# A change to a kernel

A Trainium2 kernel in raw Bass. Each change is traced through the code before it is run; then its result is given, and at the end why.

## The inputs

From the reference program:

~~~python
D_MODEL = 1024
BATCH = 1
SEQ = 512
DEPTH = 1
CHUNK = 64
N_PREV_CHUNKS = 8
HEAD_DIM = 64
N_HEADS_A = 8
REL_CLIP = 128
N_HEADS_B = 8
N_KV_B = 2
N_IDX_HEADS = 8
IDX_DIM = 64
TOPK_MAX = 256
Q_BLOCK = 128
ROPE_THETA = 500000.0
ROT_DIM = HEAD_DIM // 4
D_FF = 2816
EPS = 1e-6
WIDTH_A = N_HEADS_A * HEAD_DIM
WIDTH_B = N_HEADS_B * HEAD_DIM
WIDTH_KV_B = N_KV_B * HEAD_DIM
SPLIT_SIZES = (WIDTH_A, WIDTH_A, WIDTH_A,
               WIDTH_B, WIDTH_KV_B, WIDTH_KV_B,
               N_IDX_HEADS * IDX_DIM, IDX_DIM,
               N_IDX_HEADS,
               D_MODEL, D_MODEL)
D_IN = sum(SPLIT_SIZES)
N_MIXERS = 2
SB_HEADS = 16
SB_HEAD_DIM = D_MODEL // SB_HEADS
LRU_WIDTH = D_MODEL
LRU_BLOCKS = 16
LRU_BLOCK_W = LRU_WIDTH // LRU_BLOCKS
LRU_C = 8.0
CONV_W = 4
NORM_EPS = 1e-6
_drawn_inputs = setup_inputs
def setup_inputs(seed=0):
    out = dict(first_inputs(seed))
    for name, value in second_inputs(seed + 1).items():
        if name != "x":
            out[name + "_2"] = value
    return out
def setup_inputs(seed=0):
    import zlib
    import numpy as np
    out = dict(_drawn_inputs(seed))
    spreads = {}
    factors = {'n1_g': 4.362,
     'n2_g': 4.548,
     'rel_bias': 4.402,
     'n3_g': 6.512,
     'l0_ff1_norm_2': 6.249,
     'l0_mix_norm_2': 4.459,
     'l0_sb_q_norm_2': 8.0,
     'l0_sb_k_norm_2': 8.0,
     'l0_ff2_norm_2': 8.0}
    for name, (base, spread) in spreads.items():
        noise = np.random.default_rng([zlib.crc32(name.encode()), seed]).standard_normal(out[name].shape)
        drawn = base * np.exp(spread * noise) if base else spread * noise
        out[name] = __import__('jax').numpy.asarray(drawn.astype(out[name].dtype))
    for name, factor in factors.items():
        out[name] = (out[name] * factor).astype(out[name].dtype)
    return out
~~~

## The kernel

This version passes the check below. Parts that the changes do not touch are left out, as marked.

~~~python
from contextlib import ExitStack
import numpy as np
import concourse.bass as bass
from concourse import mybir
F32, F32R, BF16 = mybir.dt.float32, mybir.dt.float32r, mybir.dt.bfloat16
ACT, ALU = mybir.ActivationFunctionType, mybir.AluOpType
P = 128
TOK = 512
D = 1024
DT = D // P
FT = 2816 // P
QT = TOK // P
HD = 64
HEADS = 8
SB_HEADS = 16
# ... lines 16 to 21 left out
UK = 8
# ... lines 23 to 25 left out
PAIRS = SB_HEADS // 2
# ... lines 27 to 44 left out
KI, QI, KB, VB, QB, QA, KA, VA = range(8)
PROJ = [(KI, 0)] + [(QI, t) for t in range(4)] + [(what, t) for t in range(4) for what in (QA, KA, VA)] + [
    (KB, 0), (VB, 0), (QB, 0), (QB, 1), (QB, 2), (QB, 3)]
PROJ_ALONE = 8
ROPE = [n for n, (what, _) in enumerate(PROJ) if what in (KI, QI, KB, QB)]
VALUES = [n for n, (what, _) in enumerate(PROJ) if what in (VA, VB)]
QUERY = (QI, QB, QA)
STORED = {KI: 0, QI: 1, QA: 5, KA: 9, VA: 13, KB: 17, VB: 18, QB: 19}
AGAIN = (U_GATE + NSLOT - 1) // NSLOT * NSLOT
STREAM = [(0, 0), (1, 0)]
for _t in range(PAIRS - 1):
    STREAM += [(0, _t + 1), (1, _t + 1), (2, _t)]
STREAM += [(2, PAIRS - 1)]
LEAD = 3 * UK + 6
OUT_AT = [24, 25, 26, 27, 28, 30, 31, 32]
OUT_BANK = [6, 7, 6, 7, 3, 0, 5, 2]
OUT_FIRST = [6, 6, 6, 7]
AT_AGAIN = 29
# ... lines 63 to 71 stand in the diff
INDEX_AT = [place for place in ((3, 4), (4, 2), (5, 0), (5, 5), (6, 3), (7, 2)) for _ in range(2)]
ROUNDS = TOPK // 8
TOP_EACH = 2
STEPS = [(0, i, c) for c in range(4) for i in range(QT)] + [(1, i, c) for i in range(QT) for c in range(4)]
HALF = len(STEPS) // 2
HEADS_OF = [[(2 * c, 2 * c + 1) for c in range(4)], [(c, 4 + (c ^ 1)) for c in range(4)]]
GROUPS = 2 * QT
LAST_STEP = len(STEPS) + 1
BETWEEN = len(PROJ) - PROJ_ALONE + 2 * DT
def filled(t):
    first = (len(PROJ) - PROJ_ALONE) * UK
    if t < 0:
        return 0
    if t < 2 * HALF:
        return first * (t + 1) // (2 * HALF)
    return first + 2 * DT * UK * (t + 1 - 2 * HALF) // (2 * (LAST_STEP + 1 - HALF))
STARTS = [next(t for t in range(2 * LAST_STEP + 2) if filled(t) > UK * n) for n in range(BETWEEN)]
ENDS = [next(t for t in range(2 * LAST_STEP + 2) if filled(t) >= UK * (n + 1)) for n in range(BETWEEN)]
def turned_in(m):
    first = [PROJ_ALONE - 1] if m == 0 else []
    return first + [PROJ_ALONE + n for n in range(len(PROJ) - PROJ_ALONE)
# ... lines 93 to 100 left out
def build(nc, ctx, weights, consts, consts_b, ropes, rel, gain_cols, head_gains, x, out):
# ... lines 102 to 126 left out
    ident, mean_all = (const[:, n, :] for n in range(2))
    mean_head_r = place("const_r", [P, P], F32R)
    region = (fixed[0] + 511) // 512 * 512
    at = [region]
    h_hi = place("h_hi", [P, FT, TOK], F32R, at)
    h_lo = place("h_lo", [P, FT, TOK], F32R, at)
    scratch = place("scratch", [P, 7, TOK], F32, at)
    at = [region]
# ... lines 135 to 137 left out
    at = [region]
    qa = place("qa", [P, 2, TOK], F32, at)
    ka = place("ka", [P, 2, TOK], F32, at)
    va = place("va", [P, 2, QT, P], F32, at)
# ... lines 142 to 145 left out
    vb = place("vb", [P, QT, P], F32, at)
    mask = [place(f"mask{i}", [P, P * (i + 1)], F32, at) for i in range(QT)]
    at = [region + 25 * TOK * 4]
# ... lines 149 to 156 left out
    p_all = place("p_all", [P, 2, QT, TOK], F32, [over_ob[0]])
    qi = place("qi", [P, 4, TOK], F32, over_ob)
    ki = place("ki", [P, TOK], F32, over_ob)
    at = [region]
    gates = place("gates", [P, 2 * DT, TOK], F32, at)
    at = [region + 12 * TOK * 4]
# ... lines 163 to 166 left out
    wide = [P * (i + 1) for i in range(QT)]
    col = [wide[3] + wide[2], wide[3] + wide[2] + wide[0], wide[3], 0]
    long = [TOK - P * j for j in range(QT)]
    row = [0, long[0], long[0] + long[1] + long[3], long[0] + long[1]]
    turned = 3 * TOK
    SBW = sum(wide)
    at = [region]
    sb_q = [place(f"sb_q_{part}", [P, TOK], F32R, at) for part in ("hi", "lo")]
    sb_k = [place(f"sb_k_{part}", [P, TOK], F32R, at) for part in ("hi", "lo")]
    q_both = [place(f"q_both_{a}", [P, TOK], F32R, at) for a in range(2)]
    k_twice = [[place(f"k_{part}_twice_{a}", [P, TOK], F32R, at) for part in ("hi", "lo")] for a in range(2)]
    sb_v = place("sb_v", [P, QT, P], F32, at)
    so_hi = place("so_hi", [P, DT, TOK], F32R, at)
    so_lo = place("so_lo", [P, DT, TOK], F32R, at)
    sb_e = place("sb_e", [P, SBW], F32, at)
    sb_s = place("sb_s", [P, SBW], F32, at)
    sb_w = [place(f"sb_w_{a}", [P, SBW], F32, at) for a in range(2)]
    goes_on = place("goes_on", [P, SBW], F32, at)
    qk_sq = [[place(f"q_sq_{part}", [P, TOK], F32R, at) for part in ("hi", "lo")]]
    assert at[0] <= region + 2 * FT * TOK * 4
    at = [region + 2 * FT * TOK * 4 + 2 * TOK * 4]
    qk_sq += [[place(f"k_sq_{part}", [P, TOK], F32R, at) for part in ("hi", "lo")]]
    PS = ctx.enter_context(nc.psum_tensor("ps", [P, 8, TOK], F32))
    ps_flat = PS[:, :, :].rearrange("p b n -> p (b n)")
    names = """hi_done lo_done half_hi_done half_lo_done unit_done consts_in to_round_in gains_in head_gains_in rope_in bias_in cols_ready
# ... lines 192 to 199 left out
        qk_made qk_sq_done qk_sq_hi qk_sq_split qk_ms qk_ln qk_inv qk_normed qk_hi qk_split sv_made sv_turned sv_copied goes_on_made
        z_done abs_done e_done l_done sp_done sums_done lw_done
        w_done w_turned w_copied sb_pv so_hi_done so_lo_done x_part again_done stored""".split()
    S = {name: ctx.enter_context(nc.semaphore(name)) for name in names}
    raw_landed = [ctx.enter_context(nc.semaphore(f"raw_landed{s}")) for s in range(NSLOT)]
    stacked = [ctx.enter_context(nc.semaphore(f"stacked{a}")) for a in range(2)]
    x_landed = [ctx.enter_context(nc.semaphore(f"x_landed{k}")) for k in range(DT)]
    def evacuated_1(n):
        what, t = PROJ[n]
        if n in ROPE:
            return S["rope_cosed"], ROPE.index(n) + 1
        if n in VALUES:
            return S["v_made"], VALUES.index(n) + 1
# ... lines 213 to 219 left out
    def evacuated_2(n):
        c, t = STREAM[n]
        return (S["sv_made"], t + 1) if c == 2 else (S["qk_made"], 2 * t + c + 1)
    block = ctx.enter_context(nc.Block())
    @block.sync
    def _(sp):
# ... lines 226 to 234 left out
        load(2, 2)
        sp.dma_start(const[:, :, :], consts[:, 0:2]).then_inc(S["consts_in"], 16)
        sp.dma_start(to_round[:, :], consts[:, 3]).then_inc(S["to_round_in"], 16)
        load(3, 3)
        sp.dma_start(head_gain[:, 0:2], head_gains).then_inc(S["head_gains_in"], 16)
        with sp.Fori(1, U_PROJ // NSLOT) as it:
            for s in range(NSLOT):
                load_next(it, s)
        for n, (what, t) in enumerate(PROJ):
            sp.wait_ge(S["lo_done"], U_PROJ + n + 1 - NSLOT)
            s = (U_PROJ + n) % NSLOT
            sp.dma_start(raw[s][:, :, :], weights[U_PROJ + STORED[what] + t]).then_inc(raw_landed[s], 16)
        for u in range(U_GATE, AGAIN):
            sp.wait_ge(S["lo_done"], u + 1 - NSLOT)
            load(u, u % NSLOT)
        with sp.Fori(AGAIN // NSLOT, U_QKV // NSLOT) as it:
            for s in range(NSLOT):
# ... lines 252 to 257 stand in the diff
                    sp.wait_ge(S["z_done"], 2 * t - 1 + a)
# ... lines 259 to 265 stand in the diff
        for u in range(U_QKV // NSLOT * NSLOT, U_FFN4):
            n, s = u - U_QKV, u % NSLOT
            if n == 7 or n in range(10, 10 + 3 * PAIRS - 3, 3):
                stack((n - 7) // 3)
            sp.wait_ge(S["lo_done"], u + 1 - NSLOT)
            if n < 0:
                load(u, s)
            elif n < QKV_UNITS:
                c, t = STREAM[n]
                sp.dma_start(raw[s][:, :, :], weights[U_QKV + 3 * t + c]).then_inc(raw_landed[s], 16)
            elif n == AT_AGAIN:
                sp.dma_start(raw[s][:, :, :].rearrange("p (u k) c -> p u k c", u=4),
                             weights[U_SBO:U_SBO + 4, :, 6:8, :].rearrange("u p k c -> p u k c"))\
                    .then_inc(raw_landed[s], 16)
            else:
                sp.dma_start(raw[s][:, :, :], weights[U_SBO + OUT_AT.index(n)]).then_inc(raw_landed[s], 16)
        with sp.Fori(U_FFN4 // NSLOT, UNITS // NSLOT) as it:
# ... lines 283 to 285 left out
        for n in range(DT - 1):
            sp.wait_ge(S["x_updated"], DT * FFN_RES[3] + n + 1)
            sp.dma_start(out[:, n, :], X[:, n, :]).then_inc(S["stored"], 16)
        for e in range(2):
            sp.wait_ge(S["x_updated"], DT * FFN_RES[3] + DT + e)
            half = slice(TOK // 2 * e, TOK // 2 * (e + 1))
            sp.dma_start(out[:, DT - 1, half], X[:, DT - 1, half]).then_inc(S["stored"], 16)
        sp.wait_ge(S["stored"], 16 * (DT + 1))
    @block.gpsimd
    def _(pool):
        def rest(turn, s):
            pool.wait_ge(S["hi_done"], NSLOT * turn + (s + 1))
            nc.gpsimd.tensor_tensor(w_lo[s][:, :, :], raw[s][:, :, :], w_hi[s][:, :, :].bitcast(F32),
                                    ALU.subtract).then_inc(S["lo_done"], 1)
        pool.wait_ge(S["lo_done"], NSLOT)
        with pool.Fori(1, U_QKV // NSLOT) as it:
            for s in range(NSLOT):
# ... lines 303 to 312 stand in the diff
                rest(it, s)
        for s in range(UNITS % NSLOT):
            rest(UNITS // NSLOT, s)
    @block.tensor
    def _(pe):
        def unit(u, s, outs, tiles, before=None, start=True, stop=True, part=None, half=False):
            k0, k1 = part or (0, len(tiles))
            if k0 == 0 and half:
                pe.wait_ge(S["half_lo_done"], 1)
            elif k0 == 0:
                pe.wait_ge(S["lo_done"], u + 1)
            for k in range(k0, k1):
                if half and k == UK // 2:
                    pe.wait_ge(S["lo_done"], u + 1)
                hi, lo = tiles[k]
                if before:
                    before(k)
# ... lines 330 to 352 left out
        def bank_left(residuals, bank):
            at = LAST_BANK.index(bank) if residuals == FFN_RES[3] else DT - 4 + bank
            pe.wait_ge(S["x_updated"], DT * (residuals - 1) + at + 1)
        def ffn_up(n):
# ... lines 357 to 375 left out
            else:
                unit(0, 0, [0] * UK, xn, first_unit_waits(FFN_INPUT[n], FFN_STAT[n]))
                unit(1, 1, [1] * UK, xn, half=True)
# ... lines 379 to 383 left out
        def residual(u0, kinds, tiles, ready, freed, freed0):
            def body(it):
                for j in range(4):
                    pe.wait_ge(freed, 4 * it + (freed0 + j - 3))
                    for c, (k0, k1) in enumerate(kinds):
                        n_u = 4 * len(kinds)
                        at_unit = j * len(kinds) + c
                        unit(n_u * it + (u0 + at_unit), (u0 + at_unit) % NSLOT, [j] * (k1 - k0), tiles[k0:k1],
                             (lambda k, k0=k0: ready(k0 + k)) if j == 0 else None,
# ... lines 393 to 395 left out
        def ffn_down(n):
            def ready(k):
# ... lines 398 to 403 left out
            residual(FFN_BASE[n] + UP_UNITS, DOWN,
                     [(h_hi[:, k, :], h_lo[:, k, :]) for k in range(FT)], ready, freed, freed0)
        def index_scores(p):
# ... lines 407 to 414 left out
            for a in range(2):
                rows = slice(HD * a, HD * a + HD)
                pe.matmul(PS[:, index_bank(p) + a, 0:P * (i + 1)], qi[rows, t, P * i:P * (i + 1)],
                          ki[rows, 0:P * (i + 1)], start=True, stop=True).then_inc(S["idx_done"], 1)
        def projection_1():
            order = [(n, k) for n in range(PROJ_ALONE) for k in range(UK)]
            order[UK - 1:UK + 1] = [(1, 0), (0, UK - 1)]
            for n, k in order:
# ... lines 423 to 429 left out
                if (n, k) == (2, 2):
                    pe.wait_ge(S["wi_made"], 1)
                    for i in range(QT):
                        last = pe.transpose(PS[:, 6, 8 * i:8 * i + 8],
                                            scratch[HD:HD + HEADS, 6, P * i:P * (i + 1)],
                                            ident[HD:HD + HEADS, HD:HD + HEADS])
# ... lines 436 to 439 left out
        def turn_values_1(n):
            v = VALUES.index(n)
            pe.wait_ge(S["v_made"], v + 1)
            for i in range(QT):
                last = pe.transpose(PS[:, 7, P * i:P * (i + 1)], v_flat[:, P * i:P * (i + 1)], ident)
# ... lines 445 to 454 left out
        def scores(m):
# ... lines 456 to 463 left out
            for a in range(2):
                rows = slice(HD * a, HD * a + HD)
# ... lines 466 to 468 left out
        def turn_weights(n):
            br, i, c = STEPS[n]
            for a in range(2):
# ... lines 472 to 474 left out
                for j in range(i + 1):
                    last = pe.transpose(PS[:, 6 + a, P * j:P * (j + 1)],
                                        scratch[:, 2 * (n % 2) + a, P * j:P * (j + 1)], ident)
                last.then_inc(S["p_turned"], 1)
        def weigh_branch_a(c):
# ... lines 480 to 483 left out
            for j in range(QT):
                for a in range(2):
                    d = slice(HD * a, HD * a + HD)
# ... lines 487 to 489 left out
        def weigh_values(n):
            br, i, c = STEPS[n]
            group, e = divmod(n, 4)
            if br == 0:
                if e == QT - 1:
# ... lines 495 to 501 left out
            for j in range(i + 1):
                for a in range(2):
                    h = HEADS_OF[br][c][a]
                    cols, to = slice(HD * a, HD * a + HD), slice(HD * (h % 2), HD * (h % 2) + HD)
# ... lines 506 to 509 left out
        def attention_1():
            pe.wait_ge(S["relu_done"], 2 * len(INDEX))
            for m in range(LAST_STEP + 1):
# ... lines 513 to 516 left out
                if 1 <= m <= len(STEPS):
                    for n in turned_in(m - 1):
                        pe.wait_ge(S["v_copied"], VALUES.index(n) + 1)
# ... lines 520 to 542 left out
        def project(k0, k1):
            order = [*range(k0, k1)]
            if k0 == 0:
                order[UK - 1:UK + 1] = [UK, UK - 1]
            for g in order:
                n, k = divmod(g, UK)
                if k == 0 and n >= 2:
                    pe.wait_ge(*evacuated_2(n - 2))
                unit(U_QKV + n, (U_QKV + n) % NSLOT, [6 + n % 2] * UK, xn,
                     first_unit_waits(T_FFN3, S_FFN3) if n == 0 else None, part=(k, k + 1))
        def head_mean_square(t, c):
            pe.wait_ge(S["qk_sq_split"], 2 * t + c + 1)
            if t == 0 and c == 0:
                pe.wait_ge(S["x_updated"], DT * (FFN_RES[2] + 1))
            if t >= 2 and c == 0:
                pe.wait_ge(S["w_copied"], 2 * t - 2)
            pe.matmul(PS[:, 3 + c, :], mean_head_r[:, :], qk_sq[c][0][:, :], start=True, stop=False)
            pe.matmul(PS[:, 3 + c, :], mean_head_r[:, :], qk_sq[c][1][:, :], start=False, stop=True)\
              .then_inc(S["qk_ms"], 1)
        def turn_values(t):
            pe.wait_ge(S["sv_made"], t + 1)
            pe.wait_ge(S["w_copied"], 2 * t + 1)
            for i in range(QT):
                last = pe.transpose(PS[:, 4, P * i:P * (i + 1)], scratch[:, 6, P * i:P * (i + 1)], ident)
            last.then_inc(S["sv_turned"], 1)
        def stick_scores(h):
            t, a = divmod(h, 2)
            pe.wait_ge(stacked[a], 16 * 6 * (t + 1))
            if h:
                pe.wait_ge(S["lw_done"], h)
            for i in (3, 2, 0, 1):
                for part in k_twice[a]:
                    last = pe.matmul(ps_flat[:, col[i]:col[i] + wide[i]], q_both[a][:, P * i:P * (i + 1)],
                                     part[:, 0:wide[i]], start=(i > 0 and part is k_twice[a][0]),
                                     stop=(part is k_twice[a][1]), skip_group_check=True)
            last.then_inc(S["z_done"], 1)
        def turn_sticks(h, base):
            t, odd = divmod(h, 2)
            pe.wait_ge(S["w_done"], h + 1)
            if h == SB_HEADS - 1:
                pe.wait_ge(S["lw_done"], h + 1)
            elif odd:
                pe.wait_ge(S["sv_copied"], t + 1)
            elif t + 1 < PAIRS:
                pe.wait_ge(S["qk_ln"], 2 * t + 4)
            if not odd and t:
                pe.wait_ge(S["so_lo_done"], t)
            if h:
                pe.wait_ge(S["w_copied"], h)
            for i in range(QT):
                for j in range(i + 1):
                    to = base + row[j] + P * (i - j)
                    last = pe.transpose(ps_flat[:, to:to + P], sb_s[:, col[i] + P * j:col[i] + P * (j + 1)], ident)
            last.then_inc(S["w_turned"], 1)
        def weigh(t):
            pe.wait_ge(S["w_copied"], 2 * t + 2)
# ... lines 599 to 603 left out
            for j in range(QT):
                for a in range(2):
                    d = slice(HD * a, HD * a + HD)
                    last = pe.matmul(PS[d, 5, P * j:TOK], sb_v[:, j, d], sb_w[a][:, row[j]:row[j] + long[j]],
                                     start=(j == 0), stop=True, skip_group_check=True)
            last.then_inc(S["sb_pv"], 1)
        so = [(so_hi[:, k, :], so_lo[:, k, :]) for k in range(DT)]
        def out_part(n, k0, k1):
            whole = OUT_FIRST[n] if n < 4 else DT
            unit(U_QKV + OUT_AT[n], (U_QKV + OUT_AT[n]) % NSLOT, [OUT_BANK[n]] * whole, so[:whole],
                 lambda k: pe.wait_ge(S["so_lo_done"], k + 1), part=(k0, k1))
# ... lines 615 to 628 left out
                last.then_inc(S["again_done"], 1)
        def mixer_2():
            project(0, 2 * UK - 2)
            head_mean_square(0, 0)
            project(2 * UK - 2, 2 * UK + 5)
            head_mean_square(0, 1)
            project(2 * UK + 5, LEAD)
            for h in range(SB_HEADS):
                t, odd = divmod(h, 2)
                at = LEAD + 3 * UK * t
                stick_scores(h)
                if h:
                    turn_sticks(h - 1, turned)
                if h == 0:
                    project(at, at + 5)
                    head_mean_square(1, 0)
                    project(at + 5, at + 10)
# ... lines 646 to 668 stand in the diff
                    weigh(t - 1)
                    out_part(1, 4, 6)
# ... lines 671 to 691 stand in the diff
            pe.wait_ge(S["x_part"], 4)
            again(1, 0)
            pe.wait_ge(S["sv_copied"], PAIRS)
            again(2, 0)
            weigh(PAIRS - 1)
            out_part(5, 0, 3)
            out_part(4, 7, 8)
            again(0, 1)
            again(1, 1)
            again(2, 1)
            again(3, 0)
            out_part(5, 3, DT)
            out_part(6, 0, DT)
            out_part(7, 0, DT)
        pe.wait_ge(S["zeros_made"], 1)
        for _ in range(WARM):
            pe.matmul(PS[:, 7, :], zeros[:, 0:P], zeros[:, :], start=True, stop=True)
# ... lines 709 to 722 left out
    def _(act):
        def copy(dst, src):
            return nc.scalar.activation(dst, src, ACT.Copy)
        def round_weights(u, s, turn):
# ... lines 727 to 729 left out
            copy(w_hi[s][:, :, :], raw[s][:, :, :]).then_inc(S["hi_done"], 1)
# ... lines 731 to 764 left out
        def ffn_up(n):
            def tile(F, j, first=False):
                u = FFN_BASE[n] + 2 * F if isinstance(F, int) else None
                if first:
# ... lines 769 to 784 left out
                copy(h_hi[:, F, :], scratch[:, 2 + j, :]).then_inc(S["h_hi_done"], 1)
            tile(0, 0, first=True)
# ... lines 787 to 802 left out
        def projection_1():
# ... lines 804 to 807 left out
            for n in range(PROJ_ALONE):
# ... lines 809 to 811 left out
                if n == 1:
                    act.wait_ge(S["rope_added"], 1)
                    act.dma_start(ki[HD:P, :], ki[0:HD, :]).then_inc(S["ki_twice"], 16)
# ... lines 815 to 822 left out
        def copy_values(n):
            v = VALUES.index(n)
# ... lines 825 to 828 left out
            copy(dst, PS[:, 7, :].rearrange("p (i n) -> p i n", i=QT)).then_inc(S["v_copied"], 1)
        def round_group(g):
            act.wait_ge(S["pv_done"], g + 1 if g < QT else 4 * g - 8)
            if g < QT:
                dst, src = o_hi[0][:, g, :], PS[:, g % 2, :]
            else:
                dst = o_hi[1][:, :, P * (g - QT):P * (g - QT + 1)]
                src = PS[:, g % 2, :].rearrange("p (c n) -> p c n", c=4)
            copy(dst, src).then_inc(S["o_hi_done"], 1)
        def copy_turned(m):
# ... lines 839 to 841 left out
            W = P * (i + 1)
            if br == 0 and c:
                act.wait_ge(S["pv_done"], c)
            elif br == 1 and m - 1 > HALF:
                act.wait_ge(S["pv_done"], m - 1 - HALF + QT)
            for a in range(2):
# ... lines 848 to 852 left out
                copy(dst, src).then_inc(S["pt_copied"], 1)
        def attention_1():
            for m in range(LAST_STEP + 1):
                for t in (2 * m, 2 * m + 1):
                    if t in STARTS:
                        ahead(unit_between(STARTS.index(t)))
# ... lines 859 to 862 left out
                if m < len(STEPS):
                    W = P * (STEPS[m][1] + 1)
# ... lines 865 to 874 left out
        def merge():
# ... lines 876 to 880 left out
            for n in range(DT):
                ahead(U_GATE + 2 * DT + n)
                if n + 1 < DT:
                    sigmoids(n + 1)
                act.wait_ge(S["merged"], n + 1)
                copy(m_hi[:, n, :], scratch[:, 5 + n % 2, :]).then_inc(S["m_hi_done"], 1)
        def mixer_2():
            def head_square(t, c):
                act.wait_ge(S["qk_made"], 2 * t + c + 1)
                nc.scalar.activation(scratch[:, 4 + c, :], scratch[:, c, :], ACT.Square)\
                  .then_inc(S["qk_sq_done"], 1)
                if t:
                    act.wait_ge(S["qk_ms"], 2 * t + c - 1)
                act.wait_ge(S["qk_sq_done"], 2 * t + c + 1)
                copy(qk_sq[c][0][:, :], scratch[:, 4 + c, :]).then_inc(S["qk_sq_hi"], 1)
            def head_rms(t, c):
                act.wait_ge(S["qk_ms"], 2 * t + c + 1)
                nc.scalar.activation(scratch[:, 4 + c, :], PS[:, 3 + c, :], ACT.Ln, bias=eps_col[:, 0:1])\
                  .then_inc(S["qk_ln"], 1)
# ... lines 900 to 905 stand in the diff
                    act.wait_ge(S["sb_pv"], t)
                copy(sb_v[:, :, :], PS[:, 4, :].rearrange("p (i n) -> p i n", i=QT)).then_inc(S["sv_copied"], 1)
            def round_out(t):
                act.wait_ge(S["sb_pv"], t + 1)
                copy(so_hi[:, t, :], PS[:, 5, :]).then_inc(S["so_hi_done"], 1)
            def round_unit(n):
                u = U_QKV + n
                round_weights(u, u % NSLOT, u // NSLOT)
            act.preload_act_table_set("natural_log_exp_and_others")
            ahead(U_QKV)
            root_mean_square(S_FFN3)
            head_square(0, 0)
            ahead(U_QKV + 1)
            head_rms(0, 0)
# ... lines 920 to 925 stand in the diff
            for h in range(SB_HEADS):
                t, odd = divmod(h, 2)
                more = t + 1 < PAIRS
                act.wait_ge(S["z_done"], h + 1)
                if h:
                    act.wait_ge(S["sums_done"], QT * h)
                nc.scalar.activation(sb_e[:, :], ps_flat[:, 0:SBW], ACT.Abs).then_inc(S["abs_done"], 1)
                act.wait_ge(S["abs_done"], h + 1)
                nc.scalar.activation(sb_e[:, :], sb_e[:, :], ACT.Exp, scale=-1.0).then_inc(S["e_done"], 1)
                act.wait_ge(S["e_done"], h + 1)
                nc.scalar.activation(sb_e[:, :], sb_e[:, :], ACT.Ln, bias=one_col[:, 0:1]).then_inc(S["l_done"], 1)
                if not odd:
                    if more:
                        head_square(t + 1, 1)
                        head_rms(t + 1, 0)
                    if t:
                        round_out(t - 1)
# ... lines 943 to 958 stand in the diff
                if k == 2:
                    ahead(U_FFN4 - AHEAD)
                if k == 5:
                    ahead(U_FFN4 + 1 - AHEAD)
                tail(k, k % 2, MIX_RES[1], T_MIX2, S_MIX2)
        act.dma_start(gains[:, :, :], gain_cols).then_inc(S["gains_in"], 16)
        round_weights(0, 0, 0)
        act.wait_ge(S["gains_in"], 16)
        for k in range(DT):
            act.wait_ge(x_landed[k], 16)
            round_input(k, T_START)
        act.wait_ge(raw_landed[1], 16)
        copy(w_hi[1][:, 0:UK // 2, :], raw[1][:, 0:UK // 2, :]).then_inc(S["half_hi_done"], 1)
        copy(w_hi[1][:, UK // 2:UK, :], raw[1][:, UK // 2:UK, :]).then_inc(S["hi_done"], 1)
        for k in range(DT):
            if k == 3:
                round_weights(2, 2, 0)
# ... lines 976 to 992 left out
    def _(dve):
        def multiply(dst, p, q):
            return nc.vector.tensor_tensor(dst, p, q, ALU.mult)
        def scale_two(dst, p, scalar, q):
            return nc.vector.scalar_tensor_tensor(dst, p, scalar, q, ALU.mult, ALU.mult)
# ... lines 998 to 1007 left out
        def add_square(k, squares, stat):
# ... lines 1009 to 1011 left out
            nc.vector.tensor_tensor(ssq[:, :], ssq[:, :], squares, ALU.add).then_inc(S["ssq_done"], 1)
            if stat == S_FINAL:
                dve.wait_ge(S["sq2_done"], k + 1)
                nc.vector.tensor_tensor(scratch[:, 0, :], scratch[:, 0, :], scratch[:, 1, :], ALU.add)\
                    .then_inc(S["ssq2_done"], 1)
        def split_input(k, t):
            dve.wait_ge(S["xn_hi_done"], k + (DT * t + 1))
            nc.vector.scalar_tensor_tensor(xn_lo[:, k, :], X[:, k, :], gains[:, t, bass.ds(k, 1)],
                                           xn_hi[:, k, :].bitcast(F32), ALU.mult, ALU.subtract)\
                .then_inc(S["xn_lo_done"], 1)
        def ffn_up(n):
            def tile(F, j):
                u, f = 2 * F + FFN_BASE[n], F + FT * n
                dve.wait_ge(S["unit_done"], u + 1)
                multiply(scratch[:, j, :], PS[:, 2 * j, :], rstd[:, :]).then_inc(S["gate_scaled"], 1)
                dve.wait_ge(S["unit_done"], u + 2)
                multiply(scratch[:, 2 + j, :], PS[:, 2 * j + 1, :], rstd[:, :]).then_inc(S["up_scaled"], 1)
                dve.wait_ge(S["silu_done"], f + 1)
                dve.wait_ge(S["up_scaled"], f + 1)
                multiply(scratch[:, 2 + j, :], scratch[:, 2 + j, :], scratch[:, j, :]).then_inc(S["h_made"], 1)
# ... lines 1032 to 1048 left out
        def final_norms():
# ... lines 1050 to 1053 left out
            multiply(scratch[:, 4, :], PS[:, 5, :], scratch[:, 6, :]).then_inc(S["r1_made"], 1)
            dve.wait_ge(S["r1_made"], 2)
            multiply(scratch[:, 4, :], scratch[:, 4, :], scratch[:, 6, :]).then_inc(S["m2_scaled"], 1)
# ... lines 1057 to 1059 left out
            multiply(rstd[:, :], scratch[:, 5, :], scratch[:, 6, :]).then_inc(S["rstd_ready"], 1)
# ... lines 1061 to 1070 left out
        def update(k, bank, units, factor, r, t, stat, b):
            dve.wait_ge(S["unit_done"], units)
            nc.vector.scalar_tensor_tensor(X[:, k, :], PS[:, bank, :], factor, X[:, k, :],
                                           ALU.mult, ALU.add).then_inc(S["x_updated"], 1)
# ... lines 1075 to 1077 left out
        def evacuate(dst, bank, factor):
            if factor == 1.0:
                return multiply(dst, PS[:, bank, :], rstd[:, :])
            return scale_two(dst, PS[:, bank, :], factor, rstd[:, :])
        def evacuate_1(n):
            what, t = PROJ[n]
            bank = n % 4 if n < PROJ_ALONE else 2 + (n - PROJ_ALONE) % 2
            factor = HD ** -0.5 if what in QUERY else 1.0
            dve.wait_ge(S["unit_done"], U_PROJ + n + 1)
            if what == KI:
                r = slice(HD, HD + HEADS)
# ... lines 1089 to 1091 left out
            elif n in VALUES:
                v = VALUES.index(n)
# ... lines 1094 to 1100 left out
        def turn_by_angle(n, bank, factor):
            what, t = PROJ[n]
            k = ROPE.index(n)
            rows = slice(0, HD if what == KI else P)
            turned = {KI: ki[0:HD, :], QI: qi[:, t, :], KB: kb[:, :], QB: qb[:, t, :]}[what]
# ... lines 1106 to 1110 left out
            scale_two(turned, PS[rows, bank, :], factor, rope[rows, 0, :]).then_inc(S["rope_cosed"], 1)
# ... lines 1112 to 1117 left out
            nc.vector.tensor_tensor(turned, turned, scratch[rows, 4, :], ALU.subtract).then_inc(S["rope_added"], 1)
        def projection_1():
# ... lines 1120 to 1122 left out
            for n in range(2):
                multiply(rope[:, n, :], rope[:, n, :], rstd[:, :]).then_inc(S["tables_scaled"], 1)
# ... lines 1125 to 1137 left out
        def add_index(p):
            t, i = INDEX[p]
            W = P * (i + 1)
            for a in range(2):
# ... lines 1142 to 1147 left out
                if h == 0:
                    nc.vector.tensor_scalar(mask[i][:, :], relu, weight, None, ALU.mult)\
                        .then_inc(S["idx_added"], 1)
                else:
                    dve.wait_ge(S["idx_added"], 2 * p + 1 if a else 2 * (p - 3) + 2)
                    nc.vector.scalar_tensor_tensor(mask[i][:, :], relu, weight, mask[i][:, :],
                                                   ALU.mult, ALU.add).then_inc(S["idx_added"], 1)
# ... lines 1155 to 1157 left out
        def select(k):
# ... lines 1159 to 1166 left out
            if k % ROUNDS == ROUNDS - 1:
                dve.wait_ge(S["top_taken"], k + 1)
                nc.vector.tensor_scalar(mask[i][:, :], mask[i][:, :], TAKEN_BELOW, FAR, ALU.is_gt, ALU.mult)\
# ... lines 1170 to 1177 left out
        def add_bias(m):
            br, i, c = STEPS[m]
            W = P * (i + 1)
# ... lines 1181 to 1184 left out
            for a in range(2):
                add = bias[:, 2 * c + a, W - 1::-1] if br == 0 else mask[i][:, :]
# ... lines 1187 to 1189 left out
                nc.vector.tensor_tensor_reduce(scratch[:, 2 * (m % 2) + a, 0:W], PS[:, 4 + a, 0:W], add,
                                               -1.0, -FAR, ALU.add, ALU.min,
                                               row_neg_max[:, 2 * m + a:2 * m + a + 1]).then_inc(S["s_biased"], 1)
        def normalise(m):
            W = P * (STEPS[m][1] + 1)
# ... lines 1195 to 1200 left out
            for a in range(2):
                p = scratch[:, 2 * (m % 2) + a, 0:W]
                nc.vector.tensor_scalar(p, p, inv[:, a:a + 1], None, ALU.mult).then_inc(S["p_normed"], 1)
        def split_group(g):
            dve.wait_ge(S["o_hi_done"], g + 1)
            if g < QT:
                dst, hi, src = o_lo[0][:, g, :], o_hi[0][:, g, :], PS[:, g % 2, :]
            else:
                dst, hi = (part[1][:, :, P * (g - QT):P * (g - QT + 1)] for part in (o_lo, o_hi))
                src = PS[:, g % 2, :].rearrange("p (c n) -> p c n", c=4)
            nc.vector.tensor_tensor(dst, src, hi.bitcast(F32), ALU.subtract).then_inc(S["o_lo_done"], 1)
        def attention_1():
            taken = 0
            for m in range(LAST_STEP + 1):
# ... lines 1215 to 1226 left out
                for _ in range(TOP_EACH):
                    if taken < ROUNDS * (QT - 1):
# ... lines 1229 to 1233 left out
        def merge():
            for n in range(DT):
                b = 4 * (n % 2)
                dve.wait_ge(S["unit_done"], U_GATE + 2 * DT + n + 1)
                for g in range(2):
                    dve.wait_ge(S["gate_sig"], 2 * n + g + 1)
                    multiply(scratch[:, 3 + g, :], PS[:, b + g, :], gate(2 * n + g)).then_inc(S["branch_gated"], 1)
                dve.wait_ge(S["branch_gated"], 2 * n + 2)
                nc.vector.tensor_tensor(scratch[:, 5 + n % 2, :], scratch[:, 3, :], scratch[:, 4, :], ALU.add)\
                    .then_inc(S["merged"], 1)
                dve.wait_ge(S["m_hi_done"], n + 1)
                nc.vector.tensor_tensor(m_lo[:, n, :], scratch[:, 5 + n % 2, :], m_hi[:, n, :].bitcast(F32),
                                        ALU.subtract).then_inc(S["m_lo_done"], 1)
        def mixer_2():
            def make(t, c):
                n = STREAM.index((c, t))
                dve.wait_ge(S["unit_done"], U_QKV + n + 1)
                if c == 2:
                    if t:
                        dve.wait_ge(S["sv_turned"], t)
# ... lines 1254 to 1259 stand in the diff
                                        ALU.subtract).then_inc(S["qk_sq_split"], 1)
            def head_norm(t, c):
                dve.wait_ge(S["qk_inv"], 2 * t + c + 1)
                hi, lo = (part[:, :] for part in (sb_q, sb_k)[c])
                full = scratch[:, c, :]
                scale_two(full, full, head_gain[:, 2 + c:3 + c], scratch[:, 4 + c, :])\
                    .then_inc(S["qk_normed"], 1)
                dve.wait_ge(S["qk_normed"], 2 * t + c + 1)
                if t:
                    dve.wait_ge(stacked[0], 16 * 6 * t)
                    dve.wait_ge(stacked[1], 16 * 6 * t)
                nc.vector.tensor_copy(hi, full).then_inc(S["qk_hi"], 1)
                dve.wait_ge(S["qk_hi"], 2 * t + c + 1)
                nc.vector.tensor_tensor(lo, full, hi.bitcast(F32), ALU.subtract).then_inc(S["qk_split"], 1)
            def copy_sticks(h, base):
                dve.wait_ge(S["w_turned"], h + 1)
                if h >= 2:
                    dve.wait_ge(S["sb_pv"], h // 2)
                nc.vector.tensor_copy(sb_w[h % 2][:, :], ps_flat[:, base:base + SBW]).then_inc(S["w_copied"], 1)
            def sums_from_the_end(h):
                if h:
                    dve.wait_ge(S["w_turned"], h)
                dve.wait_ge(S["sp_done"], h + 1)
                for i in (3, 2, 0, 1):
                    e, s, g = (part[:, col[i]:col[i] + wide[i]][:, ::-1] for part in (sb_e, sb_s, goes_on))
                    nc.vector.tensor_tensor_scan(s, g, e, -FAR, ALU.mult, ALU.add).then_inc(S["sums_done"], 1)
                dve.wait_ge(S["sums_done"], QT * (h + 1))
                nc.vector.tensor_tensor(sb_s[:, :], ps_flat[:, 0:SBW], sb_s[:, :], ALU.subtract)\
                    .then_inc(S["lw_done"], 1)
            def split_out(t):
                dve.wait_ge(S["so_hi_done"], t + 1)
                nc.vector.tensor_tensor(so_lo[:, t, :], PS[:, 5, :], so_hi[:, t, :].bitcast(F32), ALU.subtract)\
                    .then_inc(S["so_lo_done"], 1)
            def add_first_part(n):
                dve.wait_ge(S["unit_done"], U_QKV + OUT_AT[n] + 1)
                nc.vector.tensor_tensor(X[:, n, :], PS[:, OUT_BANK[n], :], X[:, n, :], ALU.add)\
                    .then_inc(S["x_part"], 1)
            def update_from(k):
                if k < 3:
                    dve.wait_ge(S["again_done"], k + 1)
# ... lines 1300 to 1312 stand in the diff
            split_squares(0, 0)
            make(0, 1)
            split_squares(0, 1)
            head_norm(0, 0)
# ... lines 1317 to 1331 stand in the diff
                    make(t + 1, 1)
                else:
                    add_first_part(0)
                dve.wait_ge(S["l_done"], h + 1)
                nc.vector.scalar_tensor_tensor(sb_e[:, :], ps_flat[:, 0:SBW], 0.0, sb_e[:, :], ALU.max, ALU.add)\
                    .then_inc(S["sp_done"], 1)
                if not odd and more:
                    split_squares(t + 1, 1)
                sums_from_the_end(h)
                if not odd:
                    if t:
                        split_out(t - 1)
                    if more:
                        head_norm(t + 1, 0)
                        head_norm(t + 1, 1)
# ... lines 1347 to 1354 stand in the diff
                    add_first_part(3)
            copy_sticks(SB_HEADS - 1, 0)
            split_out(PAIRS - 1)
            for k in range(4):
                update(k, LAST_BANK[k], update_from(k), 1.0, MIX_RES[1], T_MIX2, None, k % 2)
            for k in range(4):
                tail(k, k % 2, T_MIX2, S_MIX2)
            for k in range(4, DT):
                update(k, LAST_BANK[k], update_from(k), 1.0, MIX_RES[1], T_MIX2, S_MIX2, k % 2)
        nc.vector.memset(zeros[:, :], 0.0).then_inc(S["zeros_made"], 1)
        nc.vector.memset(eps_col[:, :], EPS).then_inc(S["cols_ready"], 1)
        nc.vector.memset(one_col[:, :], 1.0).then_inc(S["cols_ready"], 1)
        zero_ssq(S_START)
        def first_rest(u):
            dve.wait_ge(S["hi_done"], u + 1)
            nc.vector.tensor_tensor(w_lo[u][:, :, :], raw[u][:, :, :], w_hi[u][:, :, :].bitcast(F32), ALU.subtract)\
                .then_inc(S["lo_done"], 1)
# ... lines 1372 to 1375 left out
        for half, done, signal in ((slice(0, UK // 2), S["half_hi_done"], S["half_lo_done"]),
                                   (slice(UK // 2, UK), S["hi_done"], S["lo_done"])):
            dve.wait_ge(done, 1 if signal is S["half_lo_done"] else 2)
            nc.vector.tensor_tensor(w_lo[1][:, half, :], raw[1][:, half, :], w_hi[1][:, half, :].bitcast(F32),
# ... lines 1380 to 1388 left out
        nc.vector.tensor_scalar(head_gain[:, 2:3], head_gain[:, 0:1], HD ** -0.5, None, ALU.mult)
        multiply(gains[:, T_FINAL, :], gains[:, T_FINAL, :], gains[:, G_FINAL, :])
# ... lines 1391 to 1403 left out
        for k in range(DT):
            dve.wait_ge(S["unit_done"], FFN_BASE[3] + UP_UNITS + len(DOWN) * (k + 1))
            halves = [slice(0, TOK)] if k < DT - 1 else [slice(0, TOK // 2), slice(TOK // 2, TOK)]
            for part in halves:
                nc.vector.scalar_tensor_tensor(X[:, k, part], PS[:, k % 4, part], 0.5, X[:, k, part],
                                               ALU.mult, ALU.add).then_inc(S["x_updated"], 1)
# ... lines 1410 to 1425 left out
def _mixer_units(w_in, w_a, w_b, w_out):
    width = HEADS * HD
    cut = np.cumsum([width, width, width, width, 2 * HD, 2 * HD, width, HD, HEADS, D])
    qa, ka, va, qb, kb, vb, qi, ki, wi, ga, gb = np.split(w_in, cut, axis=1)
    qb = qb.reshape(D, 2, 4, HD).transpose(0, 2, 1, 3).reshape(D, width)
    ki = np.pad(np.concatenate([ki, wi], axis=1), ((0, 0), (0, P - HD - HEADS)))
    proj = [_units(np.ascontiguousarray(w)) for w in (ki, qi, qa, ka, va, kb, vb, qb)]
    both = np.concatenate([_units(w_a), _units(w_b)], axis=2)
    gate = np.stack([_units(np.ascontiguousarray(ga)), _units(np.ascontiguousarray(gb))], axis=1)
    return proj + [gate.reshape(2 * DT, P, UK, P), both, _units(w_out)]
def _constants():
    rows, cols = np.arange(P)[:, None], np.arange(P)[None, :]
    head = (rows // HD == cols // HD)
    rot = HD // 4
    d = np.arange(P) % HD
# ... lines 1441 to 1443 left out
    consts = np.stack([rows == cols, np.full((P, P), 1.0 / D), swap, head / HD, -1.0 * upto,
# ... lines 1445 to 1489 left out
~~~

## The check

Each version is built for the chip and then run in the instruction-level simulator with its race detector on. The run must end, and the outputs must be finite and agree with the reference within bounds. A version can fail by a data race, a semaphore race, a deadlock, NaN or inf, wrong values, a read of memory that it has not written, or a refusal by the build. The simulator fills memory that was never written with NaN and refuses most reads of bytes that still belong to an earlier tile.

## Change 1, to the kernel above

~~~diff
--- before.py
+++ after.py
@@ -63,9 +63,11 @@
 PIECES = [[(0, 6), (1, 7)], [(2, 6), (3, 7)], [(4, 6), (5, 7)], [(7, 7)]]
 AGAIN_BANK = [6, 7, 4, 1]
 LAST_BANK = AGAIN_BANK + OUT_BANK[4:]
-BESIDE = [[3 * (h // 2) + 7] if h % 2 else [] for h in range(SB_HEADS - 2)] + [[27], [30]]
-BEHIND = [[]] + [[3 * (h // 2) + (8 if h % 2 else 6)] for h in range(1, SB_HEADS - 2)] + [[28, 29], [31]]
-AFTER_NORMS = [3 * t + 6 for t in range(1, PAIRS - 1)]
+ROUNDED = [[3 * (h // 2) + n for n in (7, 8, 9)] if h % 2 else [] for h in range(SB_HEADS - 2)]
+ROUNDED += [[28, 29], [30, 31]]
+ROUNDED[:2] = [[7], [8, 9]]
+AFTER_SUMS = {ROUNDED[h][0]: h for h in (*range(3, SB_HEADS - 2, 2), SB_HEADS - 2, SB_HEADS - 1)}
+AFTER_SQUARES = {3 * t + 8: t + 2 for t in range(PAIRS - 2)}
 QUARTER = HD // 8
 PARTNER = [*range(QUARTER, 2 * QUARTER), *range(QUARTER), *range(2 * QUARTER, 32)]
 INDEX = [(t, i) for t in range(4) for i in range(1, QT)]
@@ -252,6 +254,7 @@
                 load_next(it, s)
         def stack(t):
             order = [(0, 0), (1, 0), (0, 1), (1, 1)] if t == 0 else [(0, 0), (0, 1), (1, 0), (1, 1)]
+            shared = t == 0
             for c, a in order:
                 part = (sb_q, sb_k)[c]
                 if c == 0 and t:
@@ -259,7 +262,7 @@
                 rows = slice(HD * a, HD * a + HD)
                 for e, ready in ((0, S["qk_hi"]), (1, S["qk_split"])):
                     sp.wait_ge(ready, 2 * t + c + 1)
-                    for half in (e,) if c == 0 else range(2):
+                    for half in (e,) if c == 0 else (0,) if shared and a == 0 else range(2):
                         to = slice(HD * half, HD * half + HD)
                         dst = q_both[a] if c == 0 else k_twice[a][e]
                         sp.dma_start(dst[to, :].bitcast(F32), part[e][rows, :].bitcast(F32)).then_inc(stacked[a], 16)
@@ -303,10 +306,12 @@
                 rest(it, s)
         for u in range(U_QKV // NSLOT * NSLOT, U_FFN4):
             n = u - U_QKV
-            if n == 4:
-                pool.wait_ge(S["qk_split"], 2)
-            if n in AFTER_NORMS:
-                pool.wait_ge(S["qk_split"], 2 * AFTER_NORMS.index(n) + 6)
+            if n in (4, 7):
+                pool.wait_ge(S["qk_split"], 2 if n == 4 else 4)
+            if n in AFTER_SUMS:
+                pool.wait_ge(S["sums_done"], QT * (AFTER_SUMS[n] + 1))
+            if n in AFTER_SQUARES:
+                pool.wait_ge(S["qk_sq_split"], 2 * AFTER_SQUARES[n] + 1)
             rest(u // NSLOT, u % NSLOT)
         with pool.Fori(U_FFN4 // NSLOT, UNITS // NSLOT) as it:
             for s in range(NSLOT):
@@ -646,23 +651,23 @@
                     head_mean_square(1, 1)
                     project(at + 10, at + 14)
                 elif h == 1:
-                    project(at + 14, at + 20)
+                    project(at + 14, at + 21)
                     turn_values(t)
-                    project(at + 20, at + 26)
+                    project(at + 21, at + 27)
                 elif h == 2:
-                    project(at + 2, at + 5)
+                    project(at + 3, at + 6)
                     head_mean_square(t + 1, 0)
                     weigh(t - 1)
-                    project(at + 5, at + 8)
+                    project(at + 6, at + 9)
                     head_mean_square(t + 1, 1)
-                    project(at + 8, at + 10)
+                    project(at + 9, at + 12)
                 elif not odd and t + 1 < PAIRS:
-                    project(at, at + 4)
+                    project(at + 2, at + 6)
                     head_mean_square(t + 1, 0)
                     weigh(t - 1)
-                    project(at + 4, at + 5)
+                    project(at + 6, at + 7)
                     head_mean_square(t + 1, 1)
-                    project(at + 5, at + 10)
+                    project(at + 7, at + 12)
                 elif not odd:
                     pe.wait_ge(S["sv_made"], PAIRS)
                     out_part(1, 0, 4)
@@ -671,21 +676,21 @@
                     pe.wait_ge(S["x_part"], 1)
                     out_part(2, 0, 6)
                 elif t + 2 < PAIRS:
-                    project(at + 10, at + 17)
+                    project(at + 12, at + 19)
                     turn_values(t)
-                    project(at + 17, at + 24)
+                    project(at + 19, at + 26)
                 elif t + 1 < PAIRS:
-                    project(at + 10, at + 17)
+                    project(at + 12, at + 18)
+                    pe.wait_ge(S["sv_made"], PAIRS - 1)
+                    out_part(0, 0, 2)
                     turn_values(t)
-                    project(at + 17, at + 18)
-                    pe.wait_ge(S["sv_made"], PAIRS - 1)
-                    out_part(0, 0, 6)
+                    out_part(0, 2, 6)
                 else:
                     pe.wait_ge(S["x_part"], 2)
-                    out_part(3, 0, 4)
+                    out_part(3, 0, 7)
+                    pe.wait_ge(S["w_copied"], 2 * t + 1)
+                    out_part(4, 0, 7)
                     turn_values(t)
-                    out_part(3, 4, 7)
-                    out_part(4, 0, 7)
             pe.wait_ge(S["x_part"], 3)
             again(0, 0)
             turn_sticks(SB_HEADS - 1, 0)
@@ -900,6 +905,11 @@
                 act.wait_ge(S["qk_ln"], 2 * t + c + 1)
                 nc.scalar.activation(scratch[:, 4 + c, :], scratch[:, 4 + c, :], ACT.Exp, scale=-0.5)\
                   .then_inc(S["qk_inv"], 1)
+            def copy_even_sticks(t):
+                act.wait_ge(S["w_turned"], 2 * t + 1)
+                if t:
+                    act.wait_ge(S["sb_pv"], t)
+                copy(sb_w[0][:, :], ps_flat[:, turned:turned + SBW]).then_inc(S["w_copied"], 1)
             def copy_sticks_values(t):
                 act.wait_ge(S["sv_turned"], t + 1)
                 if t:
@@ -920,6 +930,10 @@
             head_square(0, 1)
             head_rms(0, 1)
             ahead(U_QKV + 2)
+            for e, ready in ((0, S["qk_hi"]), (1, S["qk_split"])):
+                act.wait_ge(ready, 2)
+                act.dma_start(k_twice[0][e][HD:P, :].bitcast(F32), sb_k[e][0:HD, :].bitcast(F32))\
+                    .then_inc(stacked[0], 16)
             head_square(1, 0)
             round_unit(5)
             round_unit(6)
@@ -943,16 +957,16 @@
                     if more:
                         head_rms(t + 1, 1)
                 else:
+                    copy_even_sticks(t)
+                early = len(ROUNDED[h]) if h == SB_HEADS - 1 else 1
+                for n in ROUNDED[h][:early]:
+                    round_unit(n)
+                if odd:
                     copy_sticks_values(t)
-                act.wait_ge(S["sums_done"], QT * (h + 1))
-                for n in BESIDE[h]:
+                for n in ROUNDED[h][early:]:
                     round_unit(n)
                 act.wait_ge(S["lw_done"], h + 1)
                 nc.scalar.activation(sb_s[:, :], sb_s[:, :], ACT.Exp).then_inc(S["w_done"], 1)
-                if odd and t + 2 < PAIRS:
-                    head_square(t + 2, 0)
-                for n in BEHIND[h]:
-                    round_unit(n)
             round_out(PAIRS - 1)
             round_unit(OUT_AT[7])
             for k in range(DT):
@@ -1254,6 +1268,13 @@
                     evacuate(scratch[:, 6, :], 6 + n % 2, 1.0).then_inc(S["sv_made"], 1)
                 else:
                     evacuate(scratch[:, c, :], 6 + n % 2, 1.0).then_inc(S["qk_made"], 1)
+            def square_and_split(t):
+                dve.wait_ge(S["qk_made"], 2 * t + 1)
+                multiply(scratch[:, 4, :], scratch[:, 0, :], scratch[:, 0, :]).then_inc(S["qk_sq_done"], 1)
+                dve.wait_ge(S["qk_ms"], 2 * t - 1)
+                dve.wait_ge(S["qk_sq_done"], 2 * t + 1)
+                nc.vector.tensor_copy(qk_sq[0][0][:, :], scratch[:, 4, :]).then_inc(S["qk_sq_hi"], 1)
+                split_squares(t, 0)
             def split_squares(t, c):
                 dve.wait_ge(S["qk_sq_hi"], 2 * t + c + 1)
                 nc.vector.tensor_tensor(qk_sq[c][1][:, :], scratch[:, 4 + c, :], qk_sq[c][0][:, :].bitcast(F32),
@@ -1300,13 +1321,6 @@
                 if k < 4:
                     dve.wait_ge(S["x_part"], k + 1)
                 return U_QKV + (AT_AGAIN if k == 3 else OUT_AT[4] if k < 3 else OUT_AT[k]) + 1
-            nc.vector.memset(goes_on[:, :], 1.0).then_inc(S["goes_on_made"], 1)
-            dve.wait_ge(S["goes_on_made"], 1)
-            for i in range(QT):
-                skip = 1 if i == 0 else 0
-                first = col[i] + P * i - 1 + skip
-                nc.vector.tensor_scalar(goes_on[:, first:first + P - skip], ident[:, skip:P], -1.0, 1.0,
-                                        ALU.mult, ALU.add).then_inc(S["goes_on_made"], 1)
             dve.wait_ge(S["rstd_ready"], S_FFN3 + 1)
             dve.wait_ge(S["cols_ready"], 3)
             make(0, 0)
@@ -1317,15 +1331,24 @@
             head_norm(0, 1)
             make(1, 0)
             split_squares(1, 0)
+            nc.vector.memset(goes_on[:, :], 1.0).then_inc(S["goes_on_made"], 1)
+            dve.wait_ge(S["goes_on_made"], 1)
+            for i in range(QT):
+                skip = 1 if i == 0 else 0
+                first = col[i] + P * i - 1 + skip
+                nc.vector.tensor_scalar(goes_on[:, first:first + P - skip], ident[:, skip:P], -1.0, 1.0,
+                                        ALU.mult, ALU.add).then_inc(S["goes_on_made"], 1)
             zero_ssq(S_MIX2)
             dve.wait_ge(S["goes_on_made"], 1 + QT)
             for h in range(SB_HEADS):
                 t, odd = divmod(h, 2)
                 more = t + 1 < PAIRS
-                if h:
+                if h and not odd:
                     copy_sticks(h - 1, turned)
                 if odd and more:
                     make(t, 2)
+                    if h == 1:
+                        make(t + 2, 0)
                 elif odd:
                     add_first_part(2)
                 elif more:
@@ -1347,8 +1370,9 @@
                     else:
                         add_first_part(1)
                 elif t + 2 < PAIRS:
-                    make(t + 2, 0)
-                    split_squares(t + 2, 0)
+                    if h > 1:
+                        make(t + 2, 0)
+                    square_and_split(t + 2)
                 elif more:
                     make(t + 1, 2)
                 else:
~~~

### Trace

1. Hunks in order.
 - Constants: `ROUNDED`, `AFTER_SUMS`, `AFTER_SQUARES` replace `BESIDE`, `BEHIND`, `AFTER_NORMS`.
 - SP `stack`: for t=0, a=0 only half 0 of `k_twice[0]` is sent (`stacked[0]`).
 - Pool: new gates on `qk_split`, `sums_done`, `qk_sq_split`.
 - PE: new cuts of `project`, `out_part`, `turn_values`, with an added `w_copied` wait.
 - ACT: `copy_even_sticks` (banks 3 to 5 into `sb_w[0]`, `w_copied`); two DMAs into `k_twice[0]`; new rounding order; a `sums_done` wait and `head_square(t + 2, 0)` removed.
 - DVE: `square_and_split` (scratch 0 and 4, `qk_sq[0]`); `goes_on` built later; odd sticks only; `make(2, 0)` earlier at h=1.

2. Rounding order. h=0 gives [7], h=1 [8,9], h=3 [10,11,12], h=13 [25,26,27], h=14 [28,29], h=15 [30,31], then `round_unit(OUT_AT[7])` is 32. Units 5 and 6 precede. Every unit appears once, ascending, as pool's `hi_done` count needs.

3. `stacked[0]` at t=0. SP sends q hi and lo (2) and k hi and lo at half 0 (2); ACT adds 2. Six times 16 is 96, equal to `16 * 6 * (t + 1)`. The ACT pair writes `k_twice[0][e][HD:P]` from `sb_k[e][0:HD]`, the same bytes as the dropped half 1. Can the two queues meet a wait early? Only the full 96 is waited for, and the Trainium skill's DMA page says only the full count means landed. Stack(1)'s first increment follows `z_done` 1, which follows PE's wait for 96. DVE's overwrite of `sb_k` in `head_norm(1, 1)` waits for 96 on both semaphores. ACT's own wait, `qk_split` 2, comes from `head_norm(0, 1)`, needing only `head_rms(0, 1)`, already issued.

4. `w_copied` now has two writers. Can ACT's increment stand in for DVE's? ACT copies heads 0, 2, ..., 14; DVE copies 1, 3, ..., 13 and finally 15. Copy h waits for `w_turned` h+1, and `turn_sticks(h)` waits for `w_copied` h. So copy 0, turn 1, copy 1, turn 2 form one chain, and head 15 joins it through `w_copied` 15. Counts cannot be swapped.

5. Banks for the ACT copy. `turned` is 1536 and SBW is 1280, so it reads banks 3, 4 and half of 5. `turn_values(t)` waits for `w_copied` 2t+1; `head_mean_square(t, 0)` waits for 2t-2; `weigh(t)` waits for 2t+2; the next turn waits for the copy. Bank 5's earlier readers end before the turn by `so_lo_done` t. `out_part(4, 0, 7)` moved ahead of `turn_values(7)` and writes bank 3, which head 14's sticks occupy; the added `pe.wait_ge(S["w_copied"], 2 * t + 1)` is 15 and closes that. Overwriting `sb_w[0]` waits for `sb_pv` t, after `weigh(t - 1)`. ACT may read PSUM and write SBUF; the operand has the same span as the `ACT.Abs` read.

6. `square_and_split(2)` at h=1. `qk_made` reads 5 after `make(2, 0)`: the earlier four are (0,0), (0,1), (1,0), (1,1). Its square makes `qk_sq_done` 5 and its copy `qk_sq_hi` 5. Could ACT's (2,1) increments arrive first? That needs `qk_made` 6, from `make(2, 1)` at h=2, queued after DVE has itself waited for `qk_sq_done` 5 and `qk_sq_hi` 5. In the other direction DVE waited for `qk_sq_hi` 4 in `split_squares(1, 1)`. At t=3 the counts are 7 and `qk_sq_hi` 6 was awaited at h=2. The read of `qk_sq[0]` by PE ends by `qk_ms` 3. Scratch 4's old value was last read by DVE in `head_norm(1, 0)`, which raised `qk_normed` 3, and DVE waited for that there; ACT rewrites it only after `qk_ms` 5, behind `qk_sq_split` 5.

7. Early `make(2, 0)` overwrites scratch 0. Its last readers are ACT's square (1,0), finished before `qk_sq_hi` 3, and DVE's `head_norm(1, 0)` low part, earlier on DVE's FIFO with `head_norm(1, 1)`'s waits between. It waits for unit 5, which PE finishes at step 47, within h=1; unit 5 needs `make(1, 1)` from h=0. No cycle.

8. PE cuts. LEAD is 30. h=0 runs 30 to 44, h=1 44 to 57, h=2 (at=54) 57 to 66, h=3 66 to 80, h=4 (at=78) 80 to 90, h=11 (at=150) to 176, h=12 (at=174) 176 to 186, h=13 186 to 192, which is 24 units. No step is lost or repeated.

9. Deadlock, first trips. Printed loads and `ahead` suggest four slots and AHEAD 2; the values are in left-out lines, as are `round_weights`' waits. Pool's rest(7) needs `qk_split` 4 (DVE h=0); rest(8) needs `qk_sq_split` 5 (DVE h=1), while unit 8 begins at step 64, in h=2. ACT at h=1: copy 0, round 8, values after PE step 50, round 9; with four slots unit 5 has finished by step 47.

10. Middle trip, h=3. Rounds 10, then `sv_turned` 2, then 11 and 12; units 7 and 8 end at steps 63 and 71, before `turn_values(1)` at 73. Unit 9 bank 7 waits for `sv_made` 2, made at the head of DVE's h=3. rest(10) needs sums 16 (h=3) and is first used at step 80 in h=4; rest(11) needs `qk_sq_split` 7, the end of h=3. stack(3) at n=16 sits behind load 15, hence rest(11), and is needed at h=6.

11. Last trips. h=13: rest(25) needs sums 56 and unit 25 is used at h=14. `out_part(0, 0, 2)` waits for `sv_made` 7, so bank 6 is clear. `make(7, 2)` needs `sv_turned` 7, which PE reaches after that part. h=14: round 29 needs unit 25, done by `out_part(1, 4, 6)`. h=15: rounds 30 and 31 now precede `copy_sticks_values(7)`; 31 would need unit 27, finished by `out_part(3, 0, 7)`, which waits for `x_part` 2 from h=14. `out_part(4, 0, 7)` needs rest(28), sums 60 of h=14. rest(30) needs sums 64, which DVE gives without unit 30. All progress.

12. Removed waits. ACT's `sums_done` before rounding protected no buffer of the rounding; `sb_e` is still guarded by `sums_done` QT*h, and `sb_s` by `lw_done`. `goes_on` is finished before h=0 by the wait for `1 + QT`; only the scans read it.

13. Weighing. Nothing remains open in the printed lines. The riskiest new access is ACT's read of banks 3 to 5 beside PE's early use of bank 3; `pe.wait_ge(S["w_copied"], 2 * t + 1)` closes it. The shared `w_copied`, `qk_sq_done` and `qk_sq_hi` are chained through waits, and `stacked[0]` is waited for only at its full count. What remains uncertain is the unseen slot waits. The forecast is that the version passes.

Verdict before the run: it passes the check (chance of passing: 88 in 100).

### Result

The version passed the check. It also gave the right result on a Trainium2 chip.

## Why change 1 passed

A near version failed with a data race:

~~~text
PsumBankConflict: PSUM bank conflict (core 0): Activation READ(ps) and the earlier PE WRITE(ps) both use PSUM bank 3, partitions 0-31, and nothing orders them: the earlier instruction is PE instruction #7532 and engine Activation is only synchronized with PE instructions through #7506.
Prior Instruction I-5730 :  PE Matmult out=[dt.float32@ps_set+1536:[[4096, 128], [1, 512]]] in=[dt.float32r@so_lo_115_set+512:[[4096, 128], [1, 512]], dt.float32r@w_hi3_64_set+128:[[1024, 128], [1, 128]]] start_tensor_calc=False stop_tensor_calc=False tile_size=(128, 128) tile_position=(0, 0) 
[cut]
~~~

From that version to this one:

~~~diff
--- before.py
+++ after.py
@@ -689,4 +689,5 @@
                     pe.wait_ge(S["x_part"], 2)
                     out_part(3, 0, 7)
+                    pe.wait_ge(S["w_copied"], 2 * t + 1)
                     out_part(4, 0, 7)
                     turn_values(t)
~~~

The riskiest place is PSUM bank 3 at h=15. `turned = 3 * TOK` is 1536, so `copy_even_sticks(7)` on ACT reads head 14's sticks from banks 3, 4 and half of 5. PE's `out_part(4, 0, 7)` writes bank 3, because `OUT_BANK` is 3 there.

Before the change, `turn_values(t)` stood ahead of `out_part(4, 0, 7)`, and its own `pe.wait_ge(S["w_copied"], 2 * t + 1)` covered the write. The change moves `turn_values(t)` behind it, so that line is repeated in front: 2 * 7 + 1 is 15, which ACT's copy of head 14 raises.

The near version lacks only this line. Its message names a PE matmul into `ps_set+1536` with `so_lo` as moving operand. Among the output parts only part 4 goes to bank 3, so the writer is pinned. The message calls the other side an Activation read of bank 3 without printing its instruction. Up to ACT's wait for `sv_turned` 8, which PE raises only after this part, only `head_rms(t, 0)` and `copy_even_sticks(t)` read bank 3 in ACT's `mixer_2`. The last `head_rms(7, 0)` runs at h=12, and PE waits for its `qk_ln` before turning head 12, so the reader is `copy_even_sticks(7)`.

The deciding rule, from the Trainium skill's PSUM page and the message, is that two engines must not touch one bank and quadrant unordered; the page measures wrong data and an error on trn2. The near version on a chip: not run.

The trace in hindsight. Step 5 decided it: it saw that `out_part(4, 0, 7)` moved ahead of `turn_values(7)`, that bank 3 still held head 14's sticks, and that the added wait at 15 closes this. Step 13 named the same line as the riskiest access. Steps 9 to 11 rested on four slots and on left-out slot waits, as step 9 said; the pass settles the deadlock doubt for the simulator, and the right result on a chip shows no hang there. The recounts of `stacked` (96), of the 192 projection steps and of the `w_copied` chain agree with the code.

To carry over. When work that writes a PSUM bank is moved ahead of a call whose wait covered that bank, check that the wait is repeated before the moved write, with the count that the bank's last reader on another engine raises.
